# A change to a kernel

A Trainium2 kernel in Tile. Each change is traced through the code before it is run; then its result is given, and at the end why.

## The inputs

From the reference program:

~~~python
D_MODEL = 1024
BATCH = 1
SEQ = 512
DEPTH = 1
HEAD_DIM = 64
N_Q_HEADS = 8
N_KV_HEADS = 2
GQA_GROUP = N_Q_HEADS // N_KV_HEADS
D_ATTN = N_Q_HEADS * HEAD_DIM
D_KV = N_KV_HEADS * HEAD_DIM
N_CONV_GROUPS = 8
D_CONV = D_MODEL - D_ATTN
D_MIX = D_ATTN + D_CONV
D_IN = D_ATTN + 2 * D_KV + 3 * D_CONV
WINDOW = 128
BLOCK = 128
CONV_WIDTH = 3
D_FF = 2816
ROPE_THETA = 10000.0
EPS = 1e-6
N_MOD = 6
DEPTH_2 = 2
N_MIXERS = 2
CHUNK = 64
RMS_EPS = 1e-6
RWKV_HEAD = 64
RWKV_HEADS = D_MODEL // RWKV_HEAD
DECAY_LORA = max(32, int(round(1.8 * D_MODEL ** 0.5 / 32)) * 32)
A_LORA = max(32, int(round(1.8 * D_MODEL ** 0.5 / 32)) * 32)
GATE_LORA = max(32, int(round(0.6 * D_MODEL ** 0.8 / 32)) * 32)
GN_EPS = 64e-5
N_SHIFT_MIX = 6
SGU_BLOCK = 128
D_SGU = D_MODEL
SGU_GROUPS = 8
SGU_GROUP_DIM = D_SGU // SGU_GROUPS
LN_EPS = 1e-5
D_FF_2 = -(-8 * D_MODEL // (3 * 256)) * 256
N_A = (DEPTH_2 + 1) // N_MIXERS + (0 if N_MIXERS == 2 else 0)
N_B = DEPTH_2 // N_MIXERS
def setup_inputs(seed=0):
    out = dict(first_inputs(seed))
    for name, value in second_inputs(seed + 1).items():
        if name != "x":
            out[name + "_2"] = value
    return out
def setup_inputs(seed=0):
    import zlib
    import numpy as np
    out = dict(_drawn_inputs(seed))
    spreads = {}
    factors = {'attn_sinks': 3.502, 'ffn_conv_b': 6.948, 'sgu_b_in_2': 4.075, 'sgu_ln_b_2': 7.987}
    for name, (base, spread) in spreads.items():
        noise = np.random.default_rng([zlib.crc32(name.encode()), seed]).standard_normal(out[name].shape)
        drawn = base * np.exp(spread * noise) if base else spread * noise
        out[name] = __import__('jax').numpy.asarray(drawn.astype(out[name].dtype))
    for name, factor in factors.items():
        out[name] = (out[name] * factor).astype(out[name].dtype)
    return out
~~~

## The kernel

This version passes the check below. Parts that the changes do not touch are left out, as marked.

~~~python
import math
from contextlib import ExitStack
import numpy as np
import concourse.bass as bass
import concourse.tile as tile
from concourse import mybir
F32 = mybir.dt.float32
F32R = mybir.dt.float32r
I32 = mybir.dt.int32
AF = mybir.ActivationFunctionType
ALU = mybir.AluOpType
AX = mybir.AxisListType
P = 128
T = 512
NB = 4
D = 1024
KD = 8
FF = 2816
RE = math.exp(-0.5)
TWO_PI = 2.0 * math.pi
def _round_bits(v, bits):
    m, e = math.frexp(v)
    return math.ldexp(round(m * (1 << bits)) / (1 << bits), e)
CW1 = _round_bits(TWO_PI, 8)
# ... lines 25 to 39 stand in the diff
    c[:, C_ID : C_ID + P] = np.eye(P, dtype=np.float32)
    s, t = i[:, None], i[None, :]
    c[:, C_MRW : C_MRW + P] = s < t
    c[:, C_MRW + P : C_MRW + 2 * P] = s <= t
    c[:, C_MRW + 2 * P : C_MRW + 3 * P] = s <= t
    c[:, C_MAT : C_MAT + P] = np.where(t > s, 0.0, -1e30)
    c[:, C_MAT + P : C_MAT + 2 * P] = np.where(t <= s, 0.0, -1e30)
# ... lines 47 to 60 stand in the diff
     ("sgu_b_in_2", 16)],
]
COL = {}
for _t, _l in enumerate(ROWS):
    _o = 0
    for _n, _k in _l:
        COL[_n] = _t * P + _o
        _o += _k
def build(ctx, tc, I, out):
    nc = tc.nc
    V, S, G, TE = nc.vector, nc.scalar, nc.gpsimd, nc.tensor
    cst = ctx.enter_context(tc.tile_pool(name="cst", bufs=1))
    padp = ctx.enter_context(tc.tile_pool(name="padp", bufs=12))
    sml = ctx.enter_context(tc.tile_pool(name="sml", bufs=6))
    pmm = ctx.enter_context(tc.tile_pool(name="pmm", bufs=4, space=bass.MemoryType.PSUM))
# ... lines 76 to 86 stand in the diff
    def T2(name, dt=F32, shape=None):
        return reg["big"].tile(shape or [P, T], dt, tag="t", name=name)
    def PM(name, shape=None):
        return pmm.tile(shape or [P, T], F32, tag="mm", name=name)
    def PS(name, shape=None):
        return psm.tile(shape or [P, T], F32, tag="sm", name=name)
    def PQ(name, shape=None):
        return pqm.tile(shape or [P, T], F32, tag="pq", name=name)
# ... lines 95 to 118 stand in the diff
        return colsf[:, o : o + 1]
    def split(src, name):
        hi = T2(name + "h", F32R)
        lo = T2(name + "l", F32R)
        S.copy(hi, src)
        V.tensor_tensor(out=lo, in0=src, in1=hi, op=ALU.subtract)
        return hi, lo
    def wchunk(W, k0, nk, c0, ncol, name, rows=P):
        raw = reg["wp"].tile([P, nk, ncol], F32, tag="raw", name=name + "r", bufs=reg["raw"])
        w = max(ncol, P)
        hi = reg["wp"].tile([P, nk, w], F32R, tag="hi", name=name + "h")
        lo = reg["wp"].tile([P, nk, w], F32R, tag="lo", name=name + "l")
        if rows == P:
            src = W[k0 * P : (k0 + nk) * P, c0 : c0 + ncol].rearrange("(k p) c -> p k c", p=P)
            nc.sync.dma_start(out=raw, in_=src)
        else:
            nc.sync.dma_start(out=raw[:rows, 0, :], in_=W[k0 : k0 + rows, c0 : c0 + ncol])
        if w > ncol:
            G.memset(hi[:, :, ncol:].bitcast(F32), 0.0)
            G.memset(lo[:, :, ncol:].bitcast(F32), 0.0)
        S.copy(hi[:rows, :, :ncol], raw[:rows])
        V.tensor_tensor(out=lo[:rows, :, :ncol], in0=raw[:rows], in1=hi[:rows, :, :ncol], op=ALU.subtract)
        return hi, lo
    def dense(hs, W, c0, name, ncol=256, k0=0, swap=False):
        nk = len(hs)
        nm = max(1, ncol // P)
        if swap:
            pss = [PM(f"{name}p{m}", [P, 2, 256]) for m in range(2)]
        else:
            pss = [PM(f"{name}p{m}") for m in range(nm)]
        if swap:
            ws = [wchunk(W, k0 + kc, 4, c0, ncol, f"{name}w{kc}") for kc in range(0, nk, 4)]
            for b in range(NB):
                o = pss[b // 2][:, b % 2, :]
                bs = slice(b * P, (b + 1) * P)
                for k in range(nk):
                    hh, hl = hs[k]
                    wh, wl = ws[k // 4]
                    TE.matmul(o, hh[:, bs], wl[:, k % 4, :], start=k == 0, stop=False)
                    TE.matmul(o, hl[:, bs], wh[:, k % 4, :], start=False, stop=False)
                    TE.matmul(o, hh[:, bs], wh[:, k % 4, :], start=False, stop=k == nk - 1)
            return pss
        for kc in range(0, nk, 4):
            n = min(4, nk - kc)
            wh, wl = wchunk(W, k0 + kc, n, c0, ncol, f"{name}w{kc}")
            for m in range(nm):
                ms = slice(m * P, (m + 1) * P)
                for k in range(n):
                    hh, hl = hs[kc + k]
                    first, last = kc + k == 0, kc + k == nk - 1
                    TE.matmul(pss[m], wl[:, k, ms], hh, start=first, stop=False)
# ... lines 170 to 175 stand in the diff
        else:
            sq = T2("sq")
            S.activation(out=sq, in_=src, func=AF.Square)
            G.tensor_tensor(out=acc, in0=acc, in1=sq, op=ALU.add)
    def colsum(acc, name):
        ps = PS(name, [P, NB])
# ... lines 182 to 210 stand in the diff
                if kk == 0 and k == 0:
                    V.tensor_scalar(out=acc, in0=raw[:, k, :], scalar1=ck, scalar2=None, op0=ALU.mult)
                else:
                    V.scalar_tensor_tensor(out=acc, in0=raw[:, k, :], scalar=ck, in1=acc, op0=ALU.mult, op1=ALU.add)
        for q in range(4):
            TE.matmul(ps[:, q : q + 1], acc[:, q * P : (q + 1) * P], ones[:, 0:1], start=True, stop=True)
        V.tensor_tensor(out=modT[:, g * 4 : (g + 1) * 4], in0=ps, in1=colsf[:, COL["ada_b"] + 4 * g : COL["ada_b"] + 4 * g + 4], op=ALU.add)
    SH1, SC1, G1, SH2, SC2, G2 = range(6)
    def mod(i, k):
# ... lines 220 to 289 stand in the diff
        S.activation(out=xq, in_=ps, func=AF.Identity, bias=bias)
        rt = T2(name + "rt")
        for a in range(2):
            nc.scalar.dma_start(out=rt[64 * a : 64 * a + 32], in_=xq[64 * a + 32 : 64 * a + 64])
            nc.scalar.dma_start(out=rt[64 * a + 32 : 64 * a + 64], in_=xq[64 * a : 64 * a + 32])
        V.tensor_tensor(out=xq, in0=xq, in1=ctab, op=ALU.mult)
        G.tensor_tensor(out=rt, in0=rt, in1=stab, op=ALU.mult)
        V.tensor_tensor(out=xq, in0=xq, in1=rt, op=ALU.add)
        if scale:
# ... lines 299 to 309 stand in the diff
    S.activation(out=vT, in_=pss[1], func=AF.Identity, bias=col("b_in", 5))
    kd = []
    for g in range(2):
        t_ = T2(f"kd{g}")
        for a in range(2):
            nc.scalar.dma_start(out=t_[64 * a : 64 * a + 64], in_=kr[64 * g : 64 * g + 64])
        kd.append(t_)
    ps = PS("vtp", [P, NB, P])
    for b in range(NB):
        TE.transpose(ps[:, b, :], vT[:, b * P : (b + 1) * P], ident)
    vtok = T2("vtok", shape=[P, NB, P])
    S.copy(vtok, ps)
    sinkb = cst.tile([P, 8], F32, name="sinkb")
    nc.scalar.dma_start(out=sinkb, in_=I["attn_sinks"].to_broadcast([P, 8]))
    amask = con[:, C_MAT : C_MAT + 256]
    ssa = cst.tile([P, NB], F32, name="ssa")
    yat = []
    def attn_scores(n):
        nk = 256 if n else 128
# ... lines 329 to 331 left out
        for g in range(2):
            for a in range(2):
                sl = slice(64 * a, 64 * a + 64)
# ... lines 335 to 342 left out
        V.tensor_tensor(out=mx, in0=mx, in1=sinkb, op=ALU.max)
        nm = small(f"nm{n}", 8)
        V.tensor_scalar(out=nm, in0=mx, scalar1=-1.0, scalar2=None, op0=ALU.mult)
        es = small(f"es{n}", 8)
        V.tensor_tensor(out=es, in0=sinkb, in1=nm, op=ALU.add)
        S.activation(out=es, in_=es, func=AF.Exp)
# ... lines 349 to 351 left out
        V.tensor_tensor(out=den, in0=den, in1=es, op=ALU.add)
# ... lines 353 to 357 left out
        for hp in range(4):
# ... lines 359 to 369 left out
        V.tensor_tensor(out=y, in0=yp, in1=den.unsqueeze(2).to_broadcast([P, 8, 64]), op=ALU.mult)
        jk = T2("jk", shape=[P, 8, 64])
        S.activation(out=jk, in_=y, func=AF.Square, accum_out=ssa[:, n : n + 1])
        yat.append(y)
    def pad_tile(name, npad):
        t_ = padp.tile([P, 516], F32, tag="pad", name=name)
        if npad:
            G.memset(t_[:, 0:npad], 0.0)
        return t_
    cacc = T2("cacc")
    ycv = []
    st = None
    for cg in range(2):
        pss = dense(hs, w_in, 768 + cg * 256, f"gb{cg}")
        if cg == 0:
            st = attn_scores(0)
        else:
            attn_pv(*st)
            st = attn_scores(2)
        gbt = []
        for m in range(2):
# ... lines 391 to 397 stand in the diff
            st = attn_scores(1)
        else:
            attn_pv(*st)
            st = attn_scores(3)
        cv = []
        for m in range(2):
            j = 2 * cg + m
            pt = pad_tile(f"cp{j}", 2)
            V.scalar_tensor_tensor(out=pt[:, 2 : 2 + T], in0=pss[m], scalar=col("b_in", 14 + j), in1=gbt[m], op0=ALU.add, op1=ALU.mult)
            t_ = T2(f"cv{j}")
            V.tensor_scalar(out=t_, in0=pt[:, 2 : 2 + T], scalar1=col("conv_w", 8 + j), scalar2=None, op0=ALU.mult)
# ... lines 409 to 426 stand in the diff
    for b in range(NB):
        V.tensor_scalar(out=yat[b], in0=yat[b], scalar1=ra[:, b : b + 1], scalar2=None, op0=ALU.mult)
    for k in range(4):
        ps = PS(f"yatp{k}")
        for b in range(NB):
            TE.transpose(ps[:, b * P : (b + 1) * P], yat[b].rearrange("p a c -> p (a c)")[:, k * P : (k + 1) * P], ident)
# ... lines 433 to 466 stand in the diff
        t_ = T2(f"gt{f}")
        V.tensor_scalar(out=t_, in0=gp[:, 2 : 2 + T], scalar1=col("ffn_conv_w", 44 + f), scalar2=col("ffn_conv_b", f), op0=ALU.mult, op1=ALU.add)
        V.scalar_tensor_tensor(out=t_, in0=gp[:, 1 : 1 + T], scalar=col("ffn_conv_w", 22 + f), in1=t_, op0=ALU.mult, op1=ALU.add)
        V.scalar_tensor_tensor(out=t_, in0=gp[:, 0:T], scalar=col("ffn_conv_w", f), in1=t_, op0=ALU.mult, op1=ALU.add)
        S.activation(out=t_, in_=t_, func=AF.Silu)
        return t_
    def act_silu(ps, f):
# ... lines 474 to 507 stand in the diff
    ydr = nc.dram_tensor("yspill", (KD, P, T), F32).ap()
    gdr = nc.dram_tensor("gspill", (2, P, T), F32).ap()
    BS = 32
    NBK = P // BS
    NP_ = 16 * NBK
    dgt = nc.dram_tensor("dg", (4, NBK, 16, BS, BS), F32).ap()
    dtt = nc.dram_tensor("dt", (4, 2, NBK, 16, BS, BS), F32).ap()
    wr = I["rwkv_w_rkv_2"]
    nka = cst.tile([P, 8], F32, name="nka")
    V.tensor_scalar(out=nka, in0=colsf[:, COL["rwkv_k_a_2"] : COL["rwkv_k_a_2"] + 8], scalar1=-1.0, scalar2=1.0, op0=ALU.mult, op1=ALU.add)
    rks = cst.tile([P, 8, 2], F32, name="rks")
    for a in range(2):
        V.tensor_scalar(out=rks[:, :, a], in0=colsf[:, COL["rwkv_r_k_2"] : COL["rwkv_r_k_2"] + 8], scalar1=con[:, C_SEL + a : C_SEL + a + 1], scalar2=None, op0=ALU.mult)
    mnegs = cst.tile([P, 64], F32, name="mnegs")
    bons = cst.tile([P, 64], F32, name="bons")
    facs = cst.tile([P, 32], F32, name="facs")
# ... lines 524 to 526 left out
    rwa = rwx.enter_context(tc.tile_pool(name="rwa", bufs=1))
    inx = ExitStack()
    mxp = inx.enter_context(tc.tile_pool(name="mxp", bufs=1))
    reg["wp"] = inx.enter_context(tc.tile_pool(name="wpb", bufs=2))
    reg["raw"] = 3
    def R2(pool, tag, name, bufs=1, dt=F32, shape=None):
        return pool.tile(shape or [P, T], dt, tag=tag, name=name, bufs=bufs)
    def split_to(src, hi, lo, eng):
        S.copy(hi, src)
        eng.tensor_tensor(out=lo, in0=src, in1=hi, op=ALU.subtract)
# ... lines 537 to 539 left out
        t_ = R2(mxp, "xx", f"xx{k}", 8)
        G.tensor_tensor(out=t_, in0=hp_[k][:, 0:T], in1=hp_[k][:, 1 : 1 + T], op=ALU.subtract)
# ... lines 542 to 549 left out
    def kr_group(m_, w, g, dst, name):
        pss = dense(m_, w, g * 256, f"{name}{g}")
# ... lines 552 to 558 left out
    def prep(j, pool, sfx):
# ... lines 560 to 580 left out
        S.activation(out=sg[:, :, 1:], in_=v4(pw), func=AF.Sigmoid, bias=col("rwkv_w0_2", j))
        at = R2(rwa, "at", f"at{j}")
        pa = lora(1, ma, f"pa{j}")
        S.activation(out=at, in_=pa, func=AF.Sigmoid, bias=col("rwkv_a0_2", j))
        kk = R2(rwa, "kk", f"kk{j}")
        V.tensor_scalar(out=kk, in0=kj, scalar1=col("rwkv_k_k_2", j), scalar2=None, op0=ALU.mult)
        sq = R2(rwa, "sq", f"sq{j}")
        S.activation(out=sq, in_=kk, func=AF.Square)
# ... lines 589 to 592 left out
        V.tensor_tensor(out=dd, in0=sg, in1=sg[:, :, 64:65].to_broadcast([P, NB, 129]), op=ALU.subtract)
        e1 = pad5(f"e1{j}")
        e2 = pad5(f"e2{j}")
        S.activation(out=e1, in_=dd, func=AF.Exp, scale=-RE)
        S.activation(out=e2, in_=dd, func=AF.Exp, scale=RE)
        k2 = R2(rwa, "k2", f"k2{j}")
        V.tensor_scalar(out=k2, in0=at, scalar1=col("rwkv_k_a_2", j), scalar2=nka[:, j : j + 1], op0=ALU.mult, op1=ALU.add)
        V.tensor_tensor(out=k2, in0=k2, in1=kj, op=ALU.mult)
        V.tensor_tensor(out=at, in0=kk, in1=at, op=ALU.mult)
        rk = R2(rwa, "rk", f"rk{j}")
        V.tensor_tensor(out=rk, in0=rj, in1=k2, op=ALU.mult)
        ps = PQ(f"psn{j}", [P, 2, NB, 2])
# ... lines 605 to 609 left out
        V.tensor_scalar(out=mneg, in0=ps[:, 0].rearrange("p a b -> p (a b)"), scalar1=1e-24, scalar2=-1.0, op0=ALU.max, op1=ALU.mult)
# ... lines 611 to 615 left out
        be = R2(pool, "be" + sfx, f"be{j}", 4 if not sfx else 2, shape=[P, NB, P])
        kh = R2(pool, "kh" + sfx, f"kh{j}", 4 if not sfx else 2, shape=[P, NB, P])
        for hf in range(2):
            hs_ = slice(2 * hf, 2 * hf + 2)
            V.tensor_tensor(out=arl[hf][:, :, 0, :], in0=v4(kk)[:, hs_, :], in1=e1[:, hs_, 0:P], op=ALU.mult)
        V.tensor_tensor(out=be, in0=v4(at), in1=e2[:, :, 1:], op=ALU.mult)
        st.update(ar=arl, be=be, kh=kh, fac=facs[:, 4 * j : 4 * j + 4], mneg=mneg, bon=bon)
        pst[j] = st
        n2 = []
        for a in range(2):
            sl = slice(64 * a, 64 * a + 64)
# ... lines 627 to 633 left out
            for n in range(NBK):
                bs = slice(BS * n, BS * n + BS)
# ... lines 636 to 639 left out
        for hf in range(2):
            hs_ = slice(2 * hf, 2 * hf + 2)
            V.tensor_tensor(out=arl[hf][:, :, 1, :], in0=v4(rj)[:, hs_, :], in1=e1[:, hs_, 1:], op=ALU.mult)
        V.tensor_tensor(out=kh, in0=v4(k2), in1=e2[:, :, 1:], op=ALU.mult)
        V.tensor_tensor(out=st["fac"][:, 0:3], in0=e1[:, 0:3, P], in1=e2[:, 1:4, 0], op=ALU.mult)
# ... lines 645 to 664 left out
    def scatter(b):
        for q in range(4):
            for n in range(NBK):
                bs = slice(BS * n, BS * n + BS)
                for w in range(2):
                    nc.sync.dma_start(out=T32[q][w][bs, :, bs], in_=dtt[b][w, n, 4 * q : 4 * q + 4].rearrange("u s t -> s u t"))
    def lev(b):
        lm = con[:, C_LEV : C_LEV + P].bitcast(I32).unsqueeze(1).to_broadcast([P, NB, P])
        lo, hi = slice(0, 64), slice(64, 128)
        scatter(b)
        yield
        for q in range(4):
            st = pst[2 * b + q // 2]
            n2t = st["n2"][q % 2]
# ... lines 679 to 708 left out
    def chain(j):
# ... lines 710 to 718 left out
        def score_a(ch):
            AK = []
            for a in range(2):
                sl = slice(64 * a, 64 * a + 64)
# ... lines 723 to 737 left out
        for ch in range(NB):
# ... lines 739 to 741 left out
            nm = f"u{j}{ch}"
# ... lines 743 to 751 left out
            pu = PM(f"{nm}u", [P, P])
# ... lines 753 to 761 left out
            if ch < NB - 1:
# ... lines 763 to 766 left out
                for a in range(2):
                    sl = slice(64 * a, 64 * a + 64)
# ... lines 769 to 792 left out
        V.tensor_scalar(out=va, in0=mv[:, :, 1], scalar1=64e-5, scalar2=None, op0=ALU.add)
        rs = small(f"rs{j}", 8)
        G.tensor_tensor(out=rs, in0=va, in1=mhalf, op=ALU.pow)
        yield
        V.tensor_tensor(out=yv, in0=yv, in1=mv[:, :, 0:1].to_broadcast([P, 8, 64]), op=ALU.subtract)
        V.tensor_tensor(out=yv, in0=yv, in1=rs.unsqueeze(2).to_broadcast([P, 8, 64]), op=ALU.mult)
        G.tensor_tensor(out=Y, in0=Y, in1=gw.unsqueeze(1).to_broadcast([P, NB, P]), op=ALU.mult)
# ... lines 800 to 804 left out
        V.tensor_tensor(out=yv, in0=yv, in1=bv, op=ALU.add)
# ... lines 806 to 809 left out
        S.activation(out=yt_, in_=pt, func=AF.Identity, bias=col("rwkv_gn_b_2", j))
# ... lines 811 to 824 left out
    def mid(c, w, ncol, c0, name, m_):
        return dense(m_, w, c0, name, ncol=ncol)[0]
    m_ = mixed(3, "xw", G)
    pw = dense(m_, I["rwkv_w1_2"], 0, "lw", ncol=64)[0]
    t_ = R2(mxp, "ev", "tw", 2)
    S.activation(out=t_, in_=pw, func=AF.Tanh)
# ... lines 831 to 833 left out
    t_ = R2(mxp, "ev", "ta", 2)
# ... lines 835 to 839 left out
    def dense_rest():
# ... lines 841 to 845 left out
        for i_, (c0, nc_) in enumerate(((0, 128), (128, 32))):
# ... lines 847 to 852 left out
        for g in range(4):
            pss = dense(mv_, wr[2], g * 256, f"rv{g}", swap=True)
# ... lines 855 to 875 left out
    for q in range(2):
        V.tensor_copy(Xt[q], ident.unsqueeze(1).to_broadcast([P, NB, P]))
    St = [rwp.tile([P, P], F32, name=f"St{q}", bufs=1) for q in range(4)]
    for q in range(4):
        V.memset(St[q], 0.0)
    def ahead(b):
        p, sx = (rwp, "B") if b == 2 else (rwa, "")
        if b < 4:
            yield from prep(2 * b, p, sx)
            yield from prep(2 * b + 1, p, sx)
            yield from inv_blocks(b)
    run(lev(0), inv_blocks(1))
    for b in range(4):
        gs = [chain(2 * b), chain(2 * b + 1), ahead(b + 2)]
        if b + 1 < 4:
            gs.append(lev(b + 1))
# ... lines 892 to 898 stand in the diff
        nc.sync.dma_start(out=t_, in_=gdr[i_])
        mg.append(split(t_, f"mg{i_}"))
    ysp = []
    for j in range(KD):
        g2h, g2l = wchunk(I["rwkv_g2_2"], 0, 1, j * P, P, f"g2_{j}")
        g3h, g3l = wchunk(I["rwkv_g2_2"], 128, 1, j * P, P, f"g3_{j}", rows=32)
        pg = PM(f"pg{j}")
        for i_, (rows, wh, wl, mm) in enumerate(((128, g2h, g2l, mg[0]), (32, g3h, g3l, mg[1]))):
            TE.matmul(pg, wl[:rows, 0, :], mm[0][:rows], start=i_ == 0, stop=False)
            TE.matmul(pg, wh[:rows, 0, :], mm[1][:rows], start=False, stop=False)
            TE.matmul(pg, wh[:rows, 0, :], mm[0][:rows], start=False, stop=i_ == 1)
        yl = T2(f"yl{j}")
        nc.sync.dma_start(out=yl, in_=ydr[j])
        V.tensor_tensor(out=yl, in0=pg, in1=yl, op=ALU.mult)
        ysp.append(split(yl, f"yg{j}"))
    xT = []
    for k in range(KD):
        t_ = T2(f"xb{k}")
        nc.scalar.dma_start(out=t_, in_=xdr[k])
        xT.append(t_)
    def residual(hh, acc, i, nj, name):
        R = bcast(rstd(acc, D, 1e-6, name), name + "R")
        acc2 = T2(name + "a2")
# ... lines 922 to 926 left out
    def normed(acc, i, nj, name):
        R = bcast(rstd(acc, D, 1e-6, name), name + "R")
        o = []
        for k in range(KD):
            t_ = T2(f"{name}t{k}")
            V.scalar_tensor_tensor(out=t_, in0=xT[k], scalar=ng(i, nj, k), in1=R, op0=ALU.mult, op1=ALU.mult)
            o.append(split(t_, f"{name}s{k}"))
        return o
    def proj_out(ysp, W, name):
        hh = []
        acc = T2(name + "acc")
        for g in range(4):
            pss = dense(ysp, W, g * 256, f"{name}{g}")
            for m in range(2):
                k = 2 * g + m
                t_ = T2(f"{name}h{k}")
                S.copy(t_, pss[m])
                mmacc(acc, t_, k == 0)
                hh.append(t_)
        return hh, acc
    def ffn_block(acc, i, name):
# ... lines 948 to 960 stand in the diff
    acc = residual(hh, acc, 0, 1, "rr1")
    acc = ffn_block(acc, 0, "fa")
    hs = normed(acc, 1, 0, "sn")
    w_s = I["sgu_w_in_2"]
    wst_ = [T2(f"wst{q}", shape=[P, 4, P]) for q in range(2)]
    wsn = [T2(f"wsn{q}", shape=[P, 4, P]) for q in range(2)]
    for q in range(2):
        nc.scalar.dma_start(out=wsn[q], in_=I["sgu_ws_2"][q * 4 : (q + 1) * 4].rearrange("g i j -> i g j"))
        ps = PS(f"wsp{q}", [P, 4, P])
        for g in range(4):
            TE.transpose(ps[:, g, :], wsn[q][:, g, :], ident)
        S.copy(wst_[q], ps)
        G.memset(wst_[q][64:128, :, 0:64], 0.0)
# ... lines 974 to 983 left out
    for g in range(4):
        pss = dense(hs, w_s, 1024 + g * 256, f"sv{g}", swap=True)
# ... lines 986 to 995 left out
        V.bn_aggr(out=mv, in_=st6)
        V.tensor_scalar(out=mv[:, 1:2], in0=mv[:, 1:2], scalar1=1e-5, scalar2=None, op0=ALU.add)
        rs = small(f"lrs{b}", 1)
        G.tensor_tensor(out=rs, in0=mv[:, 1:2], in1=mhalf[:, 0:1], op=ALU.pow)
# ... lines 1000 to 1004 left out
    for g in range(4):
        pss = dense(hs, w_s, g * 256, f"su{g}")
# ... lines 1007 to 1010 left out
    ysp = []
    for g in range(8):
        ps = PS(f"sps{g}", [P, NB, P])
        for b in range(NB):
            TE.matmul(ps[:, b, :], vv[b][g // 4][:, (g % 4) * P : (g % 4 + 1) * P], wst_[g // 4][:, g % 4, :], start=True, stop=True)
        t_ = T2(f"sgt{g}", shape=[P, NB, P])
        V.tensor_tensor(out=t_, in0=ps, in1=bsb[g // 4][:, (g % 4) * P : (g % 4 + 1) * P].unsqueeze(1).to_broadcast([P, NB, P]), op=ALU.add)
        tf = t_.rearrange("p a b -> p (a b)")
        V.tensor_tensor(out=tf, in0=tf, in1=ut[g], op=ALU.mult)
        ysp.append(split(tf, f"sgs{g}"))
    hh, acc = proj_out(ysp, I["sgu_w_out_2"], "so")
    acc = residual(hh, acc, 1, 1, "sr1")
    acc = ffn_block(acc, 1, "fb")
# ... lines 1024 to 1040 left out
_KEEP = {"c", "positions", "attn_sinks", "rwkv_gn_w_2"}
def host_arrays(inputs):
    arrays = {}
    for name in _INS:
        a = np.ascontiguousarray(inputs[name])
        if a.dtype.kind in "iu":
            a = a.astype(np.int32)
        if a.ndim > 1 and a.shape[0] == 1 and name not in _KEEP:
            a = a[0]
        arrays[name] = np.ascontiguousarray(a)
    arrays["consts"] = make_consts()
    return arrays
def kernel(**inputs):
    import concourse.bacc as _bacc
    from concourse.bass_utils import run_bass_kernel_spmd as _run
    arrays = host_arrays(inputs)
# ... lines 1057 to 1063 stand in the diff
    return r.results[0]["out_0"].reshape(1, T, D)
~~~

## The check

Each version is built for the chip and then run in the instruction-level simulator with its race detector on. The run must end, and the outputs must be finite and agree with the reference within bounds. A version can fail by a data race, a semaphore race, a deadlock, NaN or inf, wrong values, a read of memory that it has not written, or a refusal by the build. The simulator fills memory that was never written with NaN and refuses most reads of bytes that still belong to an earlier tile. Tile gives a tile its slot at its first write; tiles of one tag take their slots in the order in which the code first writes them, while other ready work may be reordered; a deadlock over slots is found when the kernel is built.

## Change 1, to the kernel above

~~~diff
--- before.py
+++ after.py
@@ -25,15 +25,15 @@
 CW2 = _round_bits(TWO_PI - CW1, 9)
 CW3 = _round_bits(TWO_PI - CW1 - CW2, 9)
 CW4 = float(np.float32(TWO_PI - CW1 - CW2 - CW3))
-NBIG = 64
+NBIG = 47
 MAGIC = 1.5 * 2.0**23
 C_ID = 0
-C_MRW = 128
-C_MAT = 512
-C_INV = 768
-C_LEV = 776
-C_SEL = C_LEV + 128
-C_END = C_SEL + 8
+C_INV = 128
+C_SEL = 136
+C_MRW = 144
+C_MAT = C_MRW + 384
+C_LEV = C_MAT + 256
+C_END = C_LEV + 128
 def make_consts():
     c = np.zeros((P, C_END), np.float32)
     i = np.arange(P)
@@ -47,14 +47,17 @@
     half = 32
     inv = np.float32(10000.0) ** (-np.arange(0, half, dtype=np.float32) / np.float32(half))
     c[:, C_INV] = inv[i % half]
-    c[:, C_INV + 1] = np.where(i % 64 < 32, -1.0, 1.0)
+    cosine = i >= 64
+    c[:, C_INV + 1] = np.where(i < 32, -1.0, 1.0)
+    c[:, C_INV + 2] = np.where(cosine, 0.25, 0.0)
+    c[:, C_INV + 3] = np.where(cosine, math.pi / 2, 0.0)
     c[:, C_LEV : C_LEV + P] = ((s // 32) % 2 == 1) & (t // 32 == s // 32 - 1)
     c[:, C_SEL] = i < 64
     c[:, C_SEL + 1] = i >= 64
     return c
 ROWS = [
-    [("c", 8), ("norm1_g", 8), ("b_in", 18), ("conv_w", 12), ("out_norm_attn_g", 4),
-     ("out_norm_conv_g", 4), ("norm2_g", 8), ("ada_b", 48), ("final_norm_g", 8)],
+    [("ada_b", 48), ("norm1_g", 8), ("b_in", 18), ("conv_w", 12), ("out_norm_attn_g", 4),
+     ("out_norm_conv_g", 4), ("norm2_g", 8), ("final_norm_g", 8)],
     [("ffn_conv_w", 66), ("ffn_conv_b", 22)],
     [("norm_gains_2", 64), ("rwkv_mix_2", 48), ("rwkv_w0_2", 8), ("rwkv_a0_2", 8)],
     [("rwkv_k_k_2", 8), ("rwkv_k_a_2", 8), ("rwkv_r_k_2", 8), ("rwkv_gn_b_2", 8),
@@ -76,11 +79,11 @@
     psm = ctx.enter_context(tc.tile_pool(name="psm", bufs=3, space=bass.MemoryType.PSUM))
     pqm = ctx.enter_context(tc.tile_pool(name="pqm", bufs=1, space=bass.MemoryType.PSUM))
     reg = {}
-    def open_region(name, nbig, raw=4, hl=3):
+    def open_region(name, nbig, raw=4, hl=5):
         x = ExitStack()
         reg["x"] = x
-        reg["big"] = x.enter_context(tc.tile_pool(name=f"big{name}", bufs=nbig))
-        reg["wp"] = x.enter_context(tc.tile_pool(name=f"wp{name}", bufs=hl))
+        reg["big"] = x.enter_context(tc.tile_pool(name=f"big{name}", bufs=nbig, reuse_waits="tile"))
+        reg["wp"] = x.enter_context(tc.tile_pool(name=f"wp{name}", bufs=hl, reuse_waits="tile"))
         reg["raw"] = raw
     ctx.callback(lambda: reg["x"].close())
     open_region("a", NBIG)
@@ -95,24 +98,44 @@
     def small(name, n, bufs=None):
         return sml.tile([P, n], F32, tag=f"s{n}", name=name)
     con = cst.tile([P, C_END], F32, name="con")
-    nc.sync.dma_start(out=con, in_=I["consts"])
+    nc.sync.dma_start(out=con[:, 0:C_MRW], in_=I["consts"][:, 0:C_MRW])
     ident = con[:, C_ID : C_ID + P]
+    cst_ = cst.tile([8, P], F32, name="cstage")
+    nc.scalar.dma_start(out=cst_, in_=I["c"].flatten().rearrange("(n p) -> n p", p=P))
     ones = cst.tile([P, P], F32, name="ones")
     V.memset(ones, 1.0)
     mhalf = cst.tile([P, 8], F32, name="mhalf")
     V.memset(mhalf, -0.5)
+    xt = []
+    for b in range(NB):
+        row = []
+        for hf in range(2):
+            t_ = T2(f"xt{b}{hf}")
+            nc.sync.dma_start(out=t_, in_=I["x"][b * P : (b + 1) * P, hf * 512 : (hf + 1) * 512])
+            row.append(t_)
+        xt.append(row)
+    cact = cst.tile([P, 8], F32, name="cact")
+    ps = PS("ps_c", [P, 8])
+    TE.transpose(ps, cst_, ident[:8, :8])
+    S.activation(out=cact, in_=ps, func=AF.Silu)
     cols = cst.tile([P, 4, P], F32, name="cols")
-    stg = T2("stg", shape=[P, 4, P])
-    G.memset(stg, 0.0)
+    stg = []
+    posi = T2("posi", I32)
     for t, lst in enumerate(ROWS):
+        st_ = T2(f"stg{t}", shape=[P, P])
+        V.memset(st_, 0.0)
         o = 0
         for n, k in lst:
-            nc.scalar.dma_start(out=stg[o : o + k, t, :], in_=I[n].flatten().rearrange("(n p) -> n p", p=P))
+            nc.scalar.dma_start(out=st_[o : o + k, :], in_=I[n].flatten().rearrange("(n p) -> n p", p=P))
             o += k
-    ps = PS("ps_cols", [P, 4, P])
-    for t in range(4):
-        TE.transpose(ps[:, t, :], stg[:, t, :], ident)
-    V.tensor_copy(cols, ps)
+        stg.append(st_)
+        if t == 0:
+            nc.scalar.dma_start(out=posi, in_=I["positions"].to_broadcast([P, T]))
+            nc.scalar.dma_start(out=con[:, C_MRW:], in_=I["consts"][:, C_MRW:])
+    def load_cols(t):
+        ps = PQ(f"ps_cols{t}", [P, P])
+        TE.transpose(ps, stg[t], ident)
+        V.tensor_copy(cols[:, t, :], ps)
     colsf = cols.rearrange("p a b -> p (a b)")
     def col(name, i=0):
         o = COL[name] + i
@@ -170,6 +193,73 @@
                     TE.matmul(pss[m], wh[:, k, ms], hl, start=False, stop=False)
                     TE.matmul(pss[m], wh[:, k, ms], hh, start=False, stop=last)
         return pss
+    HALF = (slice(0, 256), slice(256, 512))
+    def dense_multi(specs, post, name, halves=False, pre=None):
+        pss = [[PM(f"{name}{i}p{m}") for m in range(2)] for i in range(len(specs))]
+        ws = {}
+        nk = len(specs[0][0])
+        def block(i, kc, sl):
+            hs, W, c0, k0 = specs[i]
+            n = min(4, nk - kc)
+            if (i, kc) not in ws:
+                ws[i, kc] = wchunk(W, k0 + kc, n, c0, 256, f"{name}w{i}{kc}")
+            wh, wl = ws[i, kc]
+            for m in range(2):
+                ms = slice(m * P, (m + 1) * P)
+                o = pss[i][m][:, sl]
+                for k in range(n):
+                    hh, hl = hs[kc + k]
+                    TE.matmul(o, wl[:, k, ms], hh[:, sl], start=kc + k == 0, stop=False)
+                    TE.matmul(o, wh[:, k, ms], hl[:, sl], start=False, stop=False)
+                    TE.matmul(o, wh[:, k, ms], hh[:, sl], start=False, stop=kc + k == nk - 1)
+                if kc + n == nk:
+                    post(i, m, pss[i][m], sl)
+        if halves:
+            for sl in HALF:
+                for i in range(len(specs)):
+                    for kc in range(0, nk, 4):
+                        block(i, kc, sl)
+        else:
+            for kc in range(0, nk, 4):
+                if pre:
+                    pre(kc)
+                for i in range(len(specs)):
+                    block(i, kc, slice(0, T))
+    class SumSq:
+        def __init__(self, name, n=KD):
+            self.name, self.n, self.acc, self.last = name, n, T2(name + "acc"), None
+        def add(self, k, src, sl):
+            if k == 0:
+                S.activation(out=self.acc[:, sl], in_=src[:, sl], func=AF.Square)
+                return
+            sq = T2("sq")
+            S.activation(out=sq[:, sl], in_=src[:, sl], func=AF.Square)
+            if k < self.n - 1:
+                G.tensor_tensor(out=self.acc[:, sl], in0=self.acc[:, sl], in1=sq[:, sl], op=ALU.add)
+            else:
+                self.last = sq
+        def total(self, sl):
+            w = (sl.stop - sl.start) // P
+            ps = PS(self.name + "s", [P, w])
+            for b in range(w):
+                bs = slice(sl.start + b * P, sl.start + (b + 1) * P)
+                TE.matmul(ps[:, b : b + 1], self.acc[:, bs], ones[:, 0:1], start=True, stop=False)
+                TE.matmul(ps[:, b : b + 1], self.last[:, bs], ones[:, 0:1], start=False, stop=True)
+            return ps
+        def rstd(self, sl, d, eps):
+            w = (sl.stop - sl.start) // P
+            v = small(self.name + "v", w)
+            V.tensor_scalar(out=v, in0=self.total(sl), scalar1=1.0 / d, scalar2=eps, op0=ALU.mult, op1=ALU.add)
+            return rpow(v, self.name + "r", w)
+    def bcast(r, name, w=NB):
+        R = PS(name, [P, w * P])
+        for b in range(w):
+            TE.matmul(R[:, b * P : (b + 1) * P], r[:, b : b + 1].to_broadcast([P, P]), ident, start=True, stop=True)
+        return R
+    def rpow(v, name, n=NB):
+        r = small(name, n)
+        G.tensor_tensor(out=r, in0=v, in1=mhalf[:, :n], op=ALU.pow)
+        return r
     def mmacc(acc, src, first, sq_eng=None):
         if first:
             S.activation(out=acc, in_=src, func=AF.Square)
@@ -182,29 +272,18 @@
         for b in range(NB):
             TE.matmul(ps[:, b : b + 1], acc[:, b * P : (b + 1) * P], ones[:, 0:1], start=True, stop=True)
         return ps
-    def rpow(v, name, n=NB):
-        r = small(name, n)
-        G.tensor_tensor(out=r, in0=v, in1=mhalf[:, :n], op=ALU.pow)
-        return r
     def rstd(acc, d, eps, name):
         ps = colsum(acc, name + "s")
         v = small(name + "v", NB)
         V.tensor_scalar(out=v, in0=ps, scalar1=1.0 / d, scalar2=eps, op0=ALU.mult, op1=ALU.add)
         return rpow(v, name + "r")
-    def bcast(r, name):
-        R = PS(name)
-        for b in range(NB):
-            TE.matmul(R[:, b * P : (b + 1) * P], r[:, b : b + 1].to_broadcast([P, P]), ident, start=True, stop=True)
-        return R
-    cact = cst.tile([P, 8], F32, name="cact")
-    S.activation(out=cact, in_=colsf[:, COL["c"] : COL["c"] + 8], func=AF.Silu)
     modT = cst.tile([P, 48], F32, name="modT")
     ada = I["ada_w"]
     def ada_chunk(g):
-        ps = PS(f"psada{g}", [P, 4])
-        acc = T2(f"adaacc{g}")
+        ps = PQ(f"psada{g}", [P, 4])
+        acc = reg["big"].tile([P, 512], F32, tag="adaacc", name=f"adaacc{g}", bufs=2)
         for kk in range(4):
-            raw = reg["wp"].tile([P, 2, 512], F32, tag="raw", name=f"ada{g}_{kk}", bufs=4)
+            raw = reg["big"].tile([P, 2, 512], F32, tag="ada", name=f"ada{g}_{kk}", bufs=3)
             nc.sync.dma_start(out=raw, in_=ada[kk * 256 : (kk + 1) * 256, g * 512 : (g + 1) * 512].rearrange("(k p) c -> p k c", p=P))
             for k in range(2):
                 ck = cact[:, kk * 2 + k : kk * 2 + k + 1]
@@ -220,70 +299,63 @@
         return modT[:, i * 8 + k : i * 8 + k + 1]
     gs1 = cst.tile([P, 8], F32, name="gs1")
     gs2 = cst.tile([P, 8], F32, name="gs2")
-    xt = []
-    for b in range(NB):
-        row = []
-        for hf in range(2):
-            t_ = T2(f"xt{b}{hf}")
-            nc.sync.dma_start(out=t_, in_=I["x"][b * P : (b + 1) * P, hf * 512 : (hf + 1) * 512])
-            row.append(t_)
-        xt.append(row)
-    for g in (2, 3, 0, 1):
-        ada_chunk(g)
     ss = small("ss", 8)
     for b in range(NB):
         for hf in range(2):
             junk = T2("junk")
             S.activation(out=junk, in_=xt[b][hf], func=AF.Square, accum_out=ss[:, hf * 4 + b : hf * 4 + b + 1])
-    v = small("xv", NB)
-    V.tensor_tensor(out=v, in0=ss[:, 0:4], in1=ss[:, 4:8], op=ALU.add)
-    V.tensor_scalar(out=v, in0=v, scalar1=1.0 / D, scalar2=1e-6, op0=ALU.mult, op1=ALU.add)
-    r = rpow(v, "xr")
     xT = []
     for k in range(KD):
         ps = PS(f"xtp{k}")
         for b in range(NB):
             TE.transpose(ps[:, b * P : (b + 1) * P], xt[b][k // 4][:, (k % 4) * P : (k % 4 + 1) * P], ident)
         t_ = T2(f"x{k}")
-        V.tensor_copy(t_, ps)
+        if k % 2:
+            V.tensor_copy(t_, ps)
+        else:
+            S.copy(t_, ps)
         xT.append(t_)
-    R = bcast(r, "R1")
-    V.scalar_tensor_tensor(out=gs1, in0=modT[:, 8:16], scalar=1.0, in1=colsf[:, COL["norm1_g"] : COL["norm1_g"] + 8], op0=ALU.add, op1=ALU.mult)
-    def modsplit(xk, R, s, sh, name):
-        t_ = T2(name + "t")
-        V.tensor_tensor(out=t_, in0=xk, in1=R, op=ALU.mult)
-        V.tensor_scalar(out=t_, in0=t_, scalar1=s, scalar2=sh, op0=ALU.mult, op1=ALU.add)
-        return split(t_, name)
-    hs = [modsplit(xT[k], R, gs1[:, k : k + 1], mod(SH1, k), f"h1_{k}") for k in range(KD)]
-    posi = T2("posi", I32)
-    nc.scalar.dma_start(out=posi, in_=I["positions"].to_broadcast([P, T]))
-    posf = T2("posf")
-    G.tensor_copy(posf, posi)
-    ang = T2("ang")
-    G.tensor_scalar(out=ang, in0=posf, scalar1=con[:, C_INV : C_INV + 1], scalar2=None, op0=ALU.mult)
-    tabs = {}
-    for nm, off in (("cos", 0.25), ("sin", 0.0)):
-        n_ = T2("rn" + nm)
-        t_ = T2("rt" + nm)
-        u_ = T2("ru" + nm)
-        G.tensor_scalar(out=n_, in0=ang, scalar1=1.0 / TWO_PI, scalar2=off, op0=ALU.mult, op1=ALU.add)
-        G.tensor_scalar(out=n_, in0=n_, scalar1=MAGIC, scalar2=None, op0=ALU.add)
-        G.tensor_scalar(out=n_, in0=n_, scalar1=-MAGIC, scalar2=None, op0=ALU.add)
-        src = ang
-        for cw in (CW1, CW2, CW3, CW4):
-            G.tensor_scalar(out=u_, in0=n_, scalar1=cw, scalar2=None, op0=ALU.mult)
-            G.tensor_tensor(out=t_, in0=src, in1=u_, op=ALU.subtract)
-            src = t_
-        if off:
-            G.tensor_scalar(out=t_, in0=t_, scalar1=math.pi / 2, scalar2=None, op0=ALU.add)
-        G.tensor_scalar(out=t_, in0=t_, scalar1=3.1415925, scalar2=-3.1415925, op0=ALU.min, op1=ALU.max)
-        tb = T2("tab" + nm)
-        if off:
-            S.activation(out=tb, in_=t_, func=AF.Sin)
-        else:
-            S.activation(out=tb, in_=t_, func=AF.Sin, scale=con[:, C_INV + 1 : C_INV + 2])
-        tabs[nm] = tb
-    ctab, stab = tabs["cos"], tabs["sin"]
+    v = small("xv", NB)
+    V.tensor_tensor(out=v, in0=ss[:, 0:4], in1=ss[:, 4:8], op=ALU.add)
+    V.tensor_scalar(out=v, in0=v, scalar1=1.0 / D, scalar2=1e-6, op0=ALU.mult, op1=ALU.add)
+    R = bcast(rpow(v, "xr"), "R1")
+    xn = [T2(f"xn{k}") for k in range(KD)]
+    def affine_split(src, s, sh, hi, lo, sl, eng, name):
+        t_ = T2(name)
+        S.activation(out=hi[:, sl], in_=src[:, sl], func=AF.Identity, scale=s, bias=sh)
+        V.tensor_scalar(out=t_[:, sl], in0=src[:, sl], scalar1=s, scalar2=sh, op0=ALU.mult, op1=ALU.add)
+        eng.tensor_tensor(out=lo[:, sl], in0=t_[:, sl], in1=hi[:, sl], op=ALU.subtract)
+    ALL = slice(0, T)
+    load_cols(0)
+    hs = []
+    for q in range(2):
+        ada_chunk(2 + q)
+        ada_chunk(q)
+        for k in range(4 * q, 4 * q + 4):
+            V.tensor_tensor(out=xn[k], in0=xT[k], in1=R, op=ALU.mult)
+        qs = slice(4 * q, 4 * q + 4)
+        V.scalar_tensor_tensor(out=gs1[:, qs], in0=modT[:, 8 + 4 * q : 12 + 4 * q], scalar=1.0, in1=colsf[:, COL["norm1_g"] + 4 * q : COL["norm1_g"] + 4 * q + 4], op0=ALU.add, op1=ALU.mult)
+        for k in range(4 * q, 4 * q + 4):
+            hi, lo = T2(f"h1_{k}h", F32R), T2(f"h1_{k}l", F32R)
+            affine_split(xn[k], gs1[:, k : k + 1], mod(SH1, k), hi, lo, ALL, G if k % 2 else V, f"h1_{k}t")
+            hs.append((hi, lo))
+    ang, n_, t_, u_ = [reg["big"].tile([P, T], F32, tag="rope", name=f"rope{i}", bufs=4) for i in range(4)]
+    G.tensor_copy(ang, posi)
+    G.tensor_tensor(out=ang, in0=ang, in1=con[:, C_INV : C_INV + 1].to_broadcast([P, T]), op=ALU.mult)
+    G.tensor_scalar(out=n_, in0=ang, scalar1=1.0 / TWO_PI, scalar2=con[:, C_INV + 2 : C_INV + 3], op0=ALU.mult, op1=ALU.add)
+    G.tensor_scalar(out=n_, in0=n_, scalar1=MAGIC, scalar2=-MAGIC, op0=ALU.add, op1=ALU.add)
+    src = ang
+    for cw in (CW1, CW2, CW3, CW4):
+        G.tensor_scalar(out=u_, in0=n_, scalar1=cw, scalar2=None, op0=ALU.mult)
+        G.tensor_tensor(out=t_, in0=src, in1=u_, op=ALU.subtract)
+        src = t_
+    G.tensor_tensor(out=t_, in0=t_, in1=con[:, C_INV + 3 : C_INV + 4].to_broadcast([P, T]), op=ALU.add)
+    G.tensor_scalar(out=t_, in0=t_, scalar1=3.1415925, scalar2=-3.1415925, op0=ALU.min, op1=ALU.max)
+    S.activation(out=n_, in_=t_, func=AF.Sin, scale=con[:, C_INV + 1 : C_INV + 2])
+    stab, ctab = ang, u_
+    for a in range(2):
+        nc.scalar.dma_start(out=stab[64 * a : 64 * a + 64], in_=n_[0:64])
+        nc.scalar.dma_start(out=ctab[64 * a : 64 * a + 64], in_=n_[64:128])
     w_in = I["w_in"]
     def rope(ps, bias, name, scale=None):
         xq = T2(name + "x")
@@ -299,11 +371,9 @@
             V.tensor_scalar(out=xq, in0=xq, scalar1=scale, scalar2=None, op0=ALU.mult)
         return xq
     qT = []
-    for g in range(2):
-        pss = dense(hs, w_in, g * 256, f"q{g}")
-        for m in range(2):
-            qT.append(rope(pss[m], col("b_in", 2 * g + m), f"q{2 * g + m}"))
-    ada_chunk(4)
+    dense_multi([(hs, w_in, 0, 0), (hs, w_in, 256, 0)], lambda i, m, ps, sl: qT.append(rope(ps, col("b_in", 2 * i + m), f"q{2 * i + m}")), "q")
+    for t in range(1, 4):
+        load_cols(t)
     pss = dense(hs, w_in, 512, "kv")
     kr = rope(pss[0], col("b_in", 4), "k", 0.125)
     vT = T2("vT")
@@ -391,7 +461,6 @@
             t_ = T2(f"gb{cg}{m}")
             S.activation(out=t_, in_=pss[m], func=AF.Identity, bias=col("b_in", 6 + 2 * cg + m))
             gbt.append(t_)
-        ada_chunk(5 + cg * 3)
         pss = dense(hs, w_in, 1792 + cg * 256, f"xs{cg}")
         if cg == 0:
             attn_pv(*st)
@@ -409,18 +478,14 @@
             V.scalar_tensor_tensor(out=t_, in0=pt[:, 1 : 1 + T], scalar=col("conv_w", 4 + j), in1=t_, op0=ALU.mult, op1=ALU.add)
             V.scalar_tensor_tensor(out=t_, in0=pt[:, 0:T], scalar=col("conv_w", j), in1=t_, op0=ALU.mult, op1=ALU.add)
             cv.append(t_)
-        ada_chunk(6 + cg * 3)
         pss = dense(hs, w_in, 1280 + cg * 256, f"gc{cg}")
+        ada_chunk(4 + cg)
         for m in range(2):
             j = 2 * cg + m
             V.scalar_tensor_tensor(out=cv[m], in0=pss[m], scalar=col("b_in", 10 + j), in1=cv[m], op0=ALU.add, op1=ALU.mult)
             mmacc(cacc, cv[m], j == 0)
             ycv.append(cv[m])
-        ada_chunk(7 + cg * 3)
     attn_pv(*st)
-    ada_chunk(11)
-    V.scalar_tensor_tensor(out=gs2, in0=modT[:, 32:40], scalar=1.0, in1=colsf[:, COL["norm2_g"] : COL["norm2_g"] + 8], op0=ALU.add, op1=ALU.mult)
-    rc = rstd(cacc, 512, 1e-6, "rc")
     V.tensor_scalar(out=ssa, in0=ssa, scalar1=1.0 / 512, scalar2=1e-6, op0=ALU.mult, op1=ALU.add)
     ra = rpow(ssa, "ra")
     ysp = []
@@ -433,34 +498,58 @@
         t_ = T2(f"yan{k}")
         V.tensor_scalar(out=t_, in0=ps, scalar1=col("out_norm_attn_g", k), scalar2=None, op0=ALU.mult)
         ysp.append(split(t_, f"ya{k}"))
-    R = bcast(rc, "Rc")
-    for k in range(4):
-        V.scalar_tensor_tensor(out=ycv[k], in0=ycv[k], scalar=col("out_norm_conv_g", k), in1=R, op0=ALU.mult, op1=ALU.mult)
-        ysp.append(split(ycv[k], f"yc{k}"))
-    acc = T2("acc2")
-    for g in range(4):
-        pss = dense(ysp, I["w_o"], g * 256, f"wo{g}")
-        for m in range(2):
-            k = 2 * g + m
-            V.scalar_tensor_tensor(out=xT[k], in0=pss[m], scalar=mod(G1, k), in1=xT[k], op0=ALU.mult, op1=ALU.add)
-            mmacc(acc, xT[k], k == 0)
-    R = bcast(rstd(acc, D, 1e-6, "r2"), "R2")
-    hs = [modsplit(xT[k], R, gs2[:, k : k + 1], mod(SH2, k), f"h2_{k}") for k in range(KD)]
-    FSPLIT = [(0, 12), (12, 22)]
-    def ffn(hs, Wg, go, Wu, uo, Wd, act, post, name):
+    ysp += [None] * 4
+    def conv_norm(kc):
+        if kc:
+            R = bcast(rstd(cacc, 512, 1e-6, "rc"), "Rc")
+            for k in range(4):
+                V.scalar_tensor_tensor(out=ycv[k], in0=ycv[k], scalar=col("out_norm_conv_g", k), in1=R, op0=ALU.mult, op1=ALU.mult)
+                ysp[4 + k] = split(ycv[k], f"yc{k}")
+    sum2 = SumSq("n2")
+    def wo_post(k, ps, sl):
+        V.scalar_tensor_tensor(out=xT[k][:, sl], in0=ps[:, sl], scalar=mod(G1, k), in1=xT[k][:, sl], op0=ALU.mult, op1=ALU.add)
+        sum2.add(k, xT[k], sl)
+    dense_multi([(ysp, I["w_o"], g * 256, 0) for g in range(2)], lambda i, m, ps, sl: wo_post(2 * i + m, ps, sl), "wo", pre=conv_norm)
+    for g in (8, 6, 9, 7):
+        ada_chunk(g)
+    V.scalar_tensor_tensor(out=gs2, in0=modT[:, 32:40], scalar=1.0, in1=colsf[:, COL["norm2_g"] : COL["norm2_g"] + 8], op0=ALU.add, op1=ALU.mult)
+    hs = [(T2(f"h2_{k}h", F32R), T2(f"h2_{k}l", F32R)) for k in range(KD)]
+    def wo_half(i, m, ps, sl):
+        k = 4 + 2 * i + m
+        wo_post(k, ps, sl)
+        if k == KD - 1:
+            R = bcast(sum2.rstd(sl, D, 1e-6), "R2", 2)
+            for k in range(KD):
+                t_ = T2(f"n2t{k}")
+                V.tensor_tensor(out=t_[:, sl], in0=xT[k][:, sl], in1=R, op=ALU.mult)
+                affine_split(t_, gs2[:, k : k + 1], mod(SH2, k), *hs[k], sl, G if k % 2 else V, f"h2_{k}t")
+    dense_multi([(ysp, I["w_o"], g * 256, 0) for g in (2, 3)], wo_half, "wp", halves=True)
+    FSPLIT = [(0, 8), (8, 16), (16, 22)]
+    def ffn(hs, Wg, go, Wu, uo, Wd, act, post, name, mid=None):
         for hf, (f0, f1) in enumerate(FSPLIT):
             fs = []
             for f in range(f0, f1, 2):
-                pg = dense(hs, Wg, go + f * P, f"{name}g{f}")
-                gt = [act(pg[m], f + m) for m in range(2)]
-                pu = dense(hs, Wu, uo + f * P, f"{name}u{f}")
-                for m in range(2):
-                    V.tensor_tensor(out=gt[m], in0=pu[m], in1=gt[m], op=ALU.mult)
-                    fs.append(split(gt[m], f"{name}f{f + m}"))
-            for g in range(4):
-                pss = dense(fs, Wd, g * 256, f"{name}d{hf}{g}", k0=f0)
-                for m in range(2):
-                    post(hf, 2 * g + m, pss[m])
+                gt = []
+                def ev(i, m, ps, sl):
+                    if sl.stop < T:
+                        return
+                    if i == 0:
+                        gt.append(act(ps, f + m))
+                    else:
+                        V.tensor_tensor(out=gt[m], in0=ps, in1=gt[m], op=ALU.mult)
+                        fs.append(split(gt[m], f"{name}f{f + m}"))
+                if f == 0:
+                    dense_multi([(hs, Wg, go, 0), (hs, Wu, uo, 0)], ev, f"{name}a", halves=True)
+                else:
+                    dense_multi([(hs, Wg, go + f * P, 0)], ev, f"{name}g{f}")
+                    dense_multi([(hs, Wu, uo + f * P, 0)], lambda i, m, ps, sl: ev(1, m, ps, sl), f"{name}u{f}")
+                if mid:
+                    mid(f)
+            last = hf == len(FSPLIT) - 1
+            for g in range(2 if last else 4):
+                dense_multi([(fs, Wd, g * 256, f0)], lambda i, m, ps, sl: post(hf, 2 * g + m, ps, sl), f"{name}d{hf}{g}")
+            if last:
+                dense_multi([(fs, Wd, g * 256, f0) for g in (2, 3)], lambda i, m, ps, sl: post(hf, 4 + 2 * i + m, ps, sl), f"{name}e", halves=True)
     def act_conv(ps, f):
         gp = pad_tile(f"gp{f}", 2)
         S.copy(gp[:, 2 : 2 + T], ps)
@@ -474,34 +563,44 @@
         t_ = T2(f"gs{f}")
         S.activation(out=t_, in_=ps, func=AF.Silu)
         return t_
-    acc = T2("acc3")
-    acc2 = T2("acc4")
-    def post1(hf, k, ps):
-        V.scalar_tensor_tensor(out=xT[k], in0=ps, scalar=mod(G2, k), in1=xT[k], op0=ALU.mult, op1=ALU.add)
-        if hf:
-            mmacc(acc, xT[k], k == 0)
-            t_ = T2("xg")
-            V.tensor_scalar(out=t_, in0=xT[k], scalar1=col("final_norm_g", k), scalar2=None, op0=ALU.mult)
-            mmacc(acc2, t_, k == 0)
-    ffn(hs, I["w_up"], 0, I["w_up"], FF, I["w_down"], act_conv, post1, "f1")
-    rf = rstd(acc, D, 1e-6, "rf")
-    s2 = colsum(acc2, "rh")
-    v = small("rhv", NB)
-    V.tensor_tensor(out=v, in0=s2, in1=rf, op=ALU.mult)
-    V.tensor_tensor(out=v, in0=v, in1=rf, op=ALU.mult)
-    V.tensor_scalar(out=v, in0=v, scalar1=1.0 / D, scalar2=1e-6, op0=ALU.mult, op1=ALU.add)
-    rh = rpow(v, "rh")
-    Rf = bcast(rf, "Rf")
-    Rh = bcast(rh, "Rh")
+    sumf, sumg = SumSq("nf"), SumSq("ng")
     ng = lambda i, j, k: col("norm_gains_2", (i * 4 + j) * 8 + k)
     xdr = nc.dram_tensor("xspill", (KD, P, T), F32).ap()
     hp_ = []
+    fgg = cst.tile([P, 8], F32, name="fgg")
+    V.tensor_tensor(out=fgg, in0=colsf[:, COL["final_norm_g"] : COL["final_norm_g"] + 8], in1=colsf[:, COL["norm_gains_2"] : COL["norm_gains_2"] + 8], op=ALU.mult)
+    rfs = []
+    def post1(hf, k, ps, sl):
+        V.scalar_tensor_tensor(out=xT[k][:, sl], in0=ps[:, sl], scalar=mod(G2, k), in1=xT[k][:, sl], op0=ALU.mult, op1=ALU.add)
+        if hf < 2:
+            return
+        sumf.add(k, xT[k], sl)
+        t_ = T2("xg")
+        V.tensor_scalar(out=t_[:, sl], in0=xT[k][:, sl], scalar1=col("final_norm_g", k), scalar2=None, op0=ALU.mult)
+        sumg.add(k, t_, sl)
+        if k < KD - 1:
+            return
+        rf = sumf.rstd(sl, D, 1e-6)
+        rfs.append(rf)
+        v = small("rhv", 2)
+        V.tensor_tensor(out=v, in0=sumg.total(sl), in1=rf, op=ALU.mult)
+        V.tensor_tensor(out=v, in0=v, in1=rf, op=ALU.mult)
+        V.tensor_scalar(out=v, in0=v, scalar1=1.0 / D, scalar2=1e-6, op0=ALU.mult, op1=ALU.add)
+        rh = rpow(v, "rh", 2)
+        rr = small("rfh", 2)
+        G.tensor_tensor(out=rr, in0=rf, in1=rh, op=ALU.mult)
+        R = bcast(rr, "Rfh", 2)
+        for k in range(KD):
+            if sl.start == 0:
+                hp_.append(pad_tile(f"hp{k}", 1))
+            V.scalar_tensor_tensor(out=hp_[k][:, 1 + sl.start : 1 + sl.stop], in0=xT[k][:, sl], scalar=fgg[:, k : k + 1], in1=R, op0=ALU.mult, op1=ALU.mult)
+    ffn(hs, I["w_up"], 0, I["w_up"], FF, I["w_down"], act_conv, post1, "f1", mid=lambda f: ada_chunk(9 + f // 2) if f in (2, 4) else None)
+    for i_, sl in enumerate(HALF):
+        Rf = bcast(rfs[i_], f"Rf{i_}", 2)
+        for k in range(KD):
+            V.scalar_tensor_tensor(out=xT[k][:, sl], in0=xT[k][:, sl], scalar=col("final_norm_g", k), in1=Rf, op0=ALU.mult, op1=ALU.mult)
     for k in range(KD):
-        V.scalar_tensor_tensor(out=xT[k], in0=xT[k], scalar=col("final_norm_g", k), in1=Rf, op0=ALU.mult, op1=ALU.mult)
-        t_ = pad_tile(f"hp{k}", 1)
-        V.scalar_tensor_tensor(out=t_[:, 1 : 1 + T], in0=xT[k], scalar=ng(0, 0, k), in1=Rh, op0=ALU.mult, op1=ALU.mult)
         nc.scalar.dma_start(out=xdr[k], in_=xT[k])
-        hp_.append(t_)
     kdr = nc.dram_tensor("kspill", (KD, P, T), F32).ap()
     rdr = nc.dram_tensor("rspill", (KD, P, T), F32).ap()
     vdr = nc.dram_tensor("vspill", (P, NB, D), F32).ap()
@@ -892,7 +991,7 @@
         run(*gs)
     rwpx.close()
     rwx.close()
-    open_region("c", NBIG)
+    open_region("c", 58)
     mg = []
     for i_ in range(2):
         t_ = T2(f"tg{i_}")
@@ -948,13 +1047,14 @@
         hs = normed(acc, i, 2, name + "n")
         hh = [None] * KD
         acc = T2(name + "acc")
-        def post(hf, k, ps):
+        def post(hf, k, ps, sl):
             if hf == 0:
                 hh[k] = T2(f"{name}h{k}")
                 S.copy(hh[k], ps)
             else:
-                V.tensor_tensor(out=hh[k], in0=ps, in1=hh[k], op=ALU.add)
-                mmacc(acc, hh[k], k == 0)
+                V.tensor_tensor(out=hh[k][:, sl], in0=ps[:, sl], in1=hh[k][:, sl], op=ALU.add)
+                if hf == 2 and sl.stop == T:
+                    mmacc(acc, hh[k], k == 0)
         ffn(hs, I["ffn_w_gate_2"][i], 0, I["ffn_w_up_2"][i], 0, I["ffn_w_down_2"][i], act_silu, post, name)
         return residual(hh, acc, i, 3, name + "r")
     hh, acc = proj_out(ysp, I["rwkv_w_o_2"], "ro")
@@ -1057,7 +1157,7 @@
     nc = _bacc.Bacc("TRN2", target_bir_lowering=False, num_devices=1)
     aps = {n: nc.dram_tensor(f"in_{n}", a.shape, mybir.dt.from_np(a.dtype), kind="ExternalInput").ap() for n, a in arrays.items()}
     out = nc.dram_tensor("out_0", (T, D), F32, kind="ExternalOutput").ap()
-    with tile.TileContext(nc) as tc:
+    with tile.TileContext(nc, schedule_with_timeline_sim=True) as tc:
         with ExitStack() as ctx:
             build(ctx, tc, aps, out)
     r = _run(nc, [{f"in_{n}": a for n, a in arrays.items()}], core_ids=[0])
~~~

### Trace

1. The diff in order.
 - Constants: `NBIG` 64→47; `con` columns reordered; `C_INV+2` and `C_INV+3` added; `"c"` leaves `ROWS[0]`.
 - Pools: `hl` 3→5, `reuse_waits="tile"`.
 - Loads: `con` in two DMAs, `cstage`, early `xt`, four `stg` tiles, `load_cols` on PQ.
 - Helpers: `dense_multi`, `SumSq`, `bcast` with width, `rpow` moved.
 - `ada_chunk`: PQ, tags `adaacc` (2) and `ada` (3).
 - First norm by halves of k; one rope table pass in tag `rope` (4).
 - q by `dense_multi`; ada chunks moved; `wo` in two passes, the second halved by columns.
 - `ffn` in three splits with `mid`; `post1` per half; `fgg`.
 - Region c at 58; `post` takes `sl`; `schedule_with_timeline_sim=True`.

2. Constants. `C_MRW`=144, `C_MAT`=528, `C_LEV`=784, `C_END`=912, as before. `C_INV..C_INV+3` is 128..131 and `C_SEL` 136..137, so nothing overlaps. The first DMA covers 0:144 and the second 144:912. `ident`, `C_INV` and `C_SEL` lie in the first; the masks lie in the second, issued in the `t == 0` branch. Every column has a writer before its readers.

3. `ROWS[0]` holds 48+8+18+12+4+4+8+8 = 110 rows, at most 128. Each `st_` is memset in full before its row DMAs, so the transpose reads no unwritten bytes. `load_cols(0)` precedes `ada_chunk`, which reads `ada_b`. Reads before `load_cols(1..3)` are `norm1_g`, `ada_b` and `b_in`, all row 0. `cact` comes from the `[8,P]` stage with `ident[:8, :8]`, giving `[P,8]`.

4. Modulation order. Chunk g writes `modT[4g:4g+4]`. For q=0, chunks 2 and 0 fill 8:12 and 0:4; for q=1, chunks 3 and 1 fill 12:16 and 4:8. `gs1` reads `8+4q:12+4q` and `mod(SH1,k)` reads 4q..4q+3, both written. G1 (16:24) needs chunks 4 and 5, written in the cg loop by `ada_chunk(4 + cg)`. SC2 and SH2 (24:40) need 6..9, written before `gs2`. G2 (40:48) needs 10 and 11: `mid` gives `9 + f // 2` = 10 at f=2 and 11 at f=4, both before the first `post1`. All twelve are present.

5. PSUM tags. Does R1 pin a PS slot that ada needs? `ada_chunk` and `load_cols` now use PQ, and each PQ tile there is consumed at once. R1 holds one of three `psm` banks. `dense_multi` with two specs takes four PM tiles, exactly `bufs=4`. Posts and `conv_norm` take PS, not PM, so no cycle forms there.

6. Accumulation. In halves mode one bank takes columns 0:256, then 256:512. The second half's `start` clears bits over the whole bank, but the Trainium skill (PSUM) says only bits are cleared, not data, and the first half's group is complete. For i=0 both kc end before i=1, in other banks. The V read of half 0 and the PE write of half 1 share a bank; the same-tensor bank tracking orders them. `SumSq.total` finishes column b before column b+1 starts, so its bit clears do no harm either.

7. The late list in `wo`: `ysp += [None] * 4`, with the specs holding the same list object. kc=0 reads `hs[0..3]`; `pre(4)` runs `conv_norm`, filling 4..7 before `hs[4..7]` are read. No `None` reaches a matmul.

8. Halved weights: two specs by two kc is four hi/lo chunks live into the second half; `hl=5`. With nk=6 it is again four. Raw tiles die at the split. Three slots hold one chunk fewer than that; five hold all four.

9. Slots of tag `t` in region a, lifetimes in code order. First norm: xT 8, posi 1, stg 3, xn 8, hs 16 gives about 36. Attention base: xT 8, hs 16, qT 4, kd 2, vtok 1, cacc 1 = 32. `attn_scores` is partly left out; 8 heads × 256 fp32 is 8 KiB, taken as four tiles. At `attn_pv` for n=2: 32 + cv 2 + yat 2 + probabilities 4 + gbt 2 + transposed tile 1 = 43. At n=3, hs counted as still held: 32 + ycv 4 + yat 3 + 4 + 1 = 44, but hs has had its last read by then. This fits 47 under that estimate.

10. `wo_half` at half 0: xT 8, ysp 16, acc 1, last 1, new hs 16, `n2t` 1, `h2_t` 1 = 44. ffn in region a: 8+16+16 plus gt, 42 or 43; the last split has 12 fs tiles, and hs is free when `sumf` and `sumg` begin. Region c: xT 8, hs 16, hh 8, fs 16, gt 1 is 49 of 58. The SGU count depends on omitted lines; the visible part is about 44.

11. Is every half written before it is read? `SumSq.acc` at k=0 is written over 0:512. k=4..7 come by halves, and `last` is replaced per half; `total(sl)` reads `last[:, bs]` only inside `sl`. In `ev`, half 0 returns, and half 1 reads the whole bank after both halves finished. `gt` gets m=0,1 at i=0 before i=1 uses it.

12. `post1`: at k=7, half 0, `xT[0..3]` are full and `xT[4..7]` have 0:256. `fgg` × R with R = rf·rh equals the old product of both gains and both norms. `hp_` tiles are made at `sl.start == 0`, eight of twelve pads, column 0 memset, columns 1:257 and 257:513 written. xT is scaled by Rf only afterwards, ordered by WAR. Tag `s2`: rf of half 0 lives to the end while five more tiles pass; slots come from a free pool of six, so at most about four are live.

13. ffn_block `post`: hf 0 copies full width; hf 1 adds full width; hf 2 adds and squares at `sl.stop == T`, k in order 0..7, after both halves of each. Down-weight rows `k0=f0` are 0, 8, 16 with 8, 8, 6 chunks = 22.

14. Rope. Rows 0:64 are sine with sign -1 below 32; rows 64:128 add 0.25 turn and later π/2. `inv[i % 32]` matches in both halves. The fused `MAGIC, -MAGIC` needs fp32 rounding between the two ops; the skill gives GPSIMD elementwise as fp32. `stab` overwrites `ang` after its last read, `ctab` overwrites `u_`, and `n_` is written whole first. Values agree with the old tables.

15. Engines: activation with AP `scale` and `bias` into F32R is on ScalarE; G takes only SBUF operands (t_, hi, lo, acc, sq, rf, rh), never R in PSUM.

16. Space in region a: 47×2048=96256; adaacc 4096; ada 12288; rope 8192; raw 16384; hi and lo 40960: 178176. Pads 12×2064 = 24768 → 202944. Visible `cst`: con 3648, ones 512, cols 2048, cstage 512, modT 192, small ones 208, later rwkv ones 736 → 7856. `sml`, four visible tags of six at 32 bytes, is 768, with any omitted tags on top. Sum of the visible tiles about 211570 against about 212,800 (about 208 KiB). Pad rounding to 32 bytes adds 192. The visible tiles fit by about 1 KiB; omitted `sml` or `cst` tiles could break it. Region c, 58×2048+57344 = 176128, is below region a.

17. Weighing. No fault is established. The riskiest new access is the halved PSUM bank with early reads, closed by the bit-only clear and finished groups. Remaining risks are space (step 16), the attention slot peak (step 9), and the two new builder options, whose behaviour the printed lines do not show. The forecast is a pass.

Verdict before the run: it passes the check (chance of passing: 77 in 100).

### Result

The version passed the check.

## Why change 1 passed

A near version deadlocked:

~~~text
DeadlockException: Deadlock detected!
Tile faf14l_11813 (needed by I-11815, InstTensorTensor from kernel.py::147) is waiting for a slot of tag 't' of pool 'bigc' (bufs=47); all of that tag's slots are held by faf10h_11536, faf10l_11537, faf11h_11553, faf11l_11554, faf12h_11674, faf12l_11675, faf13h_11691, faf13l_11692, faf14h_11812, faf8h_11398, faf8l_11399, faf9h_11415, faf9l_11416, fah0_11067, fah1_11081, fah2_11133, fah3_11147, fah4_11199, fah5_11213, fah6_11265, fah7_11279, fans0h_10322, fans0l_10323, fans1h_10328, fans1l_10329, fans2h_10334, fans2l_10335, fans3h_10340, fans3l_10341, fans4h_10346, fans4l_10347, fans5h_10352, f [cut]
[cut]
~~~

From that version to this one:

~~~diff
--- before.py
+++ after.py
@@ -992,5 +992,5 @@
     rwpx.close()
     rwx.close()
-    open_region("c", NBIG)
+    open_region("c", 58)
     mg = []
     for i_ in range(2):
~~~

The place where the near version broke is tag `t` in region c. While `ffn_block` runs, these stay live:
- eight residual tiles `xb`, reread by `residual`
- sixteen `normed` halves, read again for every f
- eight partial sums `hh[k]`, made at `hf == 0` and needed until the last split

Each split of eight f adds sixteen `split` halves, and a gate tile is still held when the last pair is written. That is 8 + 16 + 8 + 16 + 1 = 49 slots. The passing code opens this region with `open_region("c", 58)`.

The near version differs only there, with `NBIG` = 47. Its message waits for `faf14l`, with `faf8h` to `faf14h` (13), `fah0` to `fah7` (8) and the `fans` halves (16, names partly cut) as holders. The eight `xb` tiles and the gate tiles for f = 14 and 15 would complete 47; those names are cut, so that part is likely. None can be freed while `faf14l` waits, hence the cycle.

Region a runs the same `ffn` with 47 slots safely, because `post1` adds into `xT` and keeps no `hh`: 41 at the peak. The deciding rule, from the message, is that a tile needs a free slot of its tag at its first write. The code supplies the counts.

On a chip. No chip run of this version is shown, and a pass in the simulator leaves that open.

The trace in hindsight. The forecast was right. Step 10 decided it, with "49 of 58" for region c, though it never set that count against `NBIG`.

False counts, none of which changes the verdict:
- Step 9, "xn 8, hs 16 gives about 36": `xn` is written in fours and freed by its split, so the peak is about 30.
- Step 10, "= 44": `last` is freed before `n2t` is written, and the last `n2t` before the last `lo` is written, so 42. "42 or 43" for the first ffn is 41.
- Step 12, "five more tiles pass": eight width-2 tiles follow the first `rf`.

The attention peak in step 9, the SGU figure in step 10 and the `sml` and omitted `cst` bytes in step 16 rested on left-out lines or guesses. The pass settles that slots and space suffice and that both builder options are accepted.

To carry over. When a pool's slot count is cut through a shared constant, count the live tiles of the tag for each region that uses it. The same `ffn` needs eight more slots where its `post` keeps partial sums in new tiles than where it adds into existing ones.
